# A change to a kernel

A Trainium2 kernel in raw Bass. Each change is traced through the code before it is run; then its result is given, and at the end why.

## The inputs

From the reference program:

~~~python
D_MODEL = 1024
BATCH = 1
SEQ = 1024
DEPTH = 1
CHUNK = 64
MEM_LEN = 256
D_MIX = D_MODEL
D_A = D_MIX // 2
A_GROUPS = 4
A_CH = D_A // A_GROUPS
A_BLOCK = 128
D_B = D_MIX - D_A
B_HEADS = 8
B_HEAD_DIM = D_B // B_HEADS
B_LEFT_CHUNKS = 8
B_BAND = (B_LEFT_CHUNKS + 1) * CHUNK
REL_CLIP = 128
X_HEADS = 4
X_HEAD_DIM = D_MODEL // X_HEADS
PEER_HEADS = 8
PEER_KEYS = 128
PEER_EXPERTS = PEER_KEYS * PEER_KEYS
PEER_D_KEY = 256
PEER_HALF = PEER_D_KEY // 2
PEER_TOPK = 16
PEER_TOKEN_BLOCK = 128
N_IN = 2 * D_A + 3 * D_B
DN_ALPHA = (2.0 * DEPTH) ** 0.25
DN_BETA = (8.0 * DEPTH) ** -0.25
LN_EPS = 1e-5
kernel_name = "hybrid_gmlp_chunkattn_peer_deepnorm"
_drawn_inputs = setup_inputs
def setup_inputs(seed: int = 0) -> dict:
    key = jax.random.key(seed)
    ks = jax.random.split(key, 32)
    f32 = jnp.float32
    nrm = lambda k, shp, sc: jax.random.normal(k, shp, f32) * sc
    gain = lambda k, shp: 1.0 + 0.05 * jax.random.normal(k, shp, f32)
    L = DEPTH
    return {
        "x": nrm(ks[0], (BATCH, SEQ, D_MODEL), 1.0),
        "mem": nrm(ks[1], (BATCH, MEM_LEN, D_MODEL), 1.0),
        "ln_in_g": gain(ks[2], (D_MODEL,)),
        "ln_in_b": nrm(ks[3], (D_MODEL,), 0.05),
        "w_in": nrm(ks[4], (L, D_MODEL, N_IN), D_MODEL ** -0.5),
        "gate_ln_g": gain(ks[5], (L, D_A)),
        "gate_ln_b": nrm(ks[6], (L, D_A), 0.05),
        "w_sp": nrm(ks[7], (L, A_GROUPS, A_BLOCK, A_BLOCK), A_BLOCK ** -0.5),
        "b_sp": gain(ks[8], (L, A_GROUPS, A_BLOCK)),
        "rel_bias": nrm(ks[9], (L, B_HEADS, 2 * REL_CLIP + 1), 0.1),
        "w_out": nrm(ks[10], (L, D_MIX, D_MODEL), DN_BETA * D_MIX ** -0.5),
        "ln1_g": gain(ks[11], (L, D_MODEL)),
        "ln1_b": nrm(ks[12], (L, D_MODEL), 0.05),
        "w_xq": nrm(ks[13], (L, D_MODEL, D_MODEL), D_MODEL ** -0.5),
        "w_xk": nrm(ks[14], (L, D_MODEL, D_MODEL), D_MODEL ** -0.5),
        "w_xv": nrm(ks[15], (L, D_MODEL, D_MODEL), DN_BETA * D_MODEL ** -0.5),
        "w_xo": nrm(ks[16], (L, D_MODEL, D_MODEL), DN_BETA * D_MODEL ** -0.5),
        "ln2_g": gain(ks[17], (L, D_MODEL)),
        "ln2_b": nrm(ks[18], (L, D_MODEL), 0.05),
        "w_pq": nrm(ks[19], (L, D_MODEL, PEER_HEADS * PEER_D_KEY), D_MODEL ** -0.5),
        "sub_keys": nrm(ks[20], (L, PEER_HEADS, 2, PEER_KEYS, PEER_HALF), PEER_HALF ** -0.5),
        "expert_u": nrm(ks[21], (L, PEER_EXPERTS, D_MODEL), D_MODEL ** -0.5),
        "expert_v": nrm(ks[22], (L, PEER_EXPERTS, D_MODEL), DN_BETA),
        "ln3_g": gain(ks[23], (L, D_MODEL)),
        "ln3_b": nrm(ks[24], (L, D_MODEL), 0.05),
    }
def setup_inputs(seed=0):
    import zlib
    import numpy as np
    out = dict(_drawn_inputs(seed))
    spreads = {}
    factors = {'rel_bias': 4.103}
    for name, (base, spread) in spreads.items():
        noise = np.random.default_rng([zlib.crc32(name.encode()), seed]).standard_normal(out[name].shape)
        drawn = base * np.exp(spread * noise) if base else spread * noise
        out[name] = __import__('jax').numpy.asarray(drawn.astype(out[name].dtype))
    for name, factor in factors.items():
        out[name] = (out[name] * factor).astype(out[name].dtype)
    return out
~~~

## The kernel

This version passes the check below. Parts that the changes do not touch are left out, as marked.

~~~python
from contextlib import ExitStack
import concourse.bass as bass
from concourse import mybir
F32 = mybir.dt.float32
F32R = mybir.dt.float32r
BF16 = mybir.dt.bfloat16
U32 = mybir.dt.uint32
ACT = mybir.ActivationFunctionType
ALU = mybir.AluOpType
AX = mybir.AxisListType
P = 128
D = 1024
T = 1024
KT = D // P
TT = T // P
HALF = 512
# ... lines 17 to 20 left out
B_HEADS = 8
B_HD = D_B // B_HEADS
BAND = 8 * CHUNK
SPAN = BAND + P
# ... lines 25 to 34 left out
GBLK = 64
ALPHA = 2.0 ** 0.25
EPS = 1e-5
MASKED = -1e30
LOWEST = -3.4e38
def layer_program(nc, x, mem, ln_in_g, ln_in_b, w_in, gate_ln_g, gate_ln_b, w_sp, b_sp, rel_bias, w_out,
# ... lines 41 to 45 left out
    h0_d = dram("h0_d", [T, D])
    h1_d = dram("h1_d", [T, D])
    h2_d = dram("h2_d", [T, D])
# ... lines 49 to 56 left out
    act_d = dram("act_d", [P, P, T // 2])
    gate_d = dram("gate_d", [T // 2 // GBLK, P, P, GBLK])
    stage_sems = []
    def sem(name):
        stage_sems.append(nc.alloc_semaphore(name=name))
        return stage_sems[-1]
# ... lines 63 to 67 left out
        def sb(name, shape, dt=F32):
            return stage.enter_context(nc.sbuf_tensor(name, shape, dt))
# ... lines 70 to 75 left out
        pe.matmul(ps, l_hi, r_hi, start=first, stop=False)
        pe.matmul(ps, l_hi, r_lo, start=False, stop=False)
        return pe.matmul(ps, l_lo, r_hi, start=False, stop=last)
    with top:
        tsb, _ = local(top)
# ... lines 81 to 114 left out
        class RowNorm:
# ... lines 116 to 132 left out
            def statistics(self, dve, j, x):
                i = j % 2
                for c in range(2):
                    self.link(dve, dve.bn_stats(self.stats[:, i, c, :], x[:, c * HALF:(c + 1) * HALF]))
                self.link(dve, dve.bn_aggr(self.mv[:, i, :], self.stats[:, i, :, :].rearrange("p a b -> p (a b)")))
                dve.tensor_scalar(self.var[:, i:i + 1], self.mv[:, i, 1:2], EPS, None, ALU.add).then_inc(self.var_done, 1)
            def square_root(self, act, j):
                i = j % 2
                act.wait_ge(self.var_done, j + 1)
                act.activation(self.root[:, i:i + 1], self.var[:, i:i + 1], ACT.Sqrt).then_inc(self.root_done, 1)
            def scale(self, dve, j):
                i = j % 2
                dve.wait_ge(self.root_done, j + 1)
                if j >= 2:
                    dve.wait_ge(self.unit_done, j - 1)
                self.link(dve, dve.reciprocal(self.rstd[:, i:i + 1], self.root[:, i:i + 1]))
                dve.tensor_scalar(self.shift[:, i:i + 1], self.mv[:, i, 0:1], self.rstd[:, i:i + 1], -1.0,
                                  ALU.mult, ALU.mult).then_inc(self.scale_done, 1)
            def normalise(self, act, j, x):
                i = j % 2
                act.wait_ge(self.scale_done, j + 1)
                act.activation(x, x, ACT.Identity, scale=self.rstd[:, i:i + 1], bias=self.shift[:, i:i + 1]).then_inc(self.unit_done, 1)
            def times_gain(self, dve, j, x):
                if j == 0:
                    dve.wait_ge(self.gb_in, 32)
                dve.wait_ge(self.unit_done, j + 1)
                dve.tensor_tensor(x, x, self.g_sb[:], ALU.mult).then_inc(self.gain_done, 1)
# ... lines 160 to 164 left out
        def norm_stage(tag, gain, bias, resid, dest, weight=None):
            ROWS = TT if weight is None else 4
# ... lines 167 to 171 left out
            row_in = [sem(f"{tag}_row_in{i}") for i in range(ROWS)]
            stored = [sem(f"{tag}_stored{i}") for i in range(ROWS)]
            mm_done, sum_done = sem(f"{tag}_mm"), sem(f"{tag}_sum")
            tr_done, hi_done, lo_done = sem(f"{tag}_tr"), sem(f"{tag}_hi"), sem(f"{tag}_lo")
            with ExitStack() as stage:
                sb, pb = local(stage)
                ln = RowNorm(tag, sb, gain, bias)
# ... lines 179 to 287 left out
        class Gating:
# ... lines 289 to 348 left out
            def vector_step(self, dve, u):
# ... lines 350 to 358 left out
                if j is not None:
# ... lines 360 to 364 left out
                    dve.tensor_scalar(self.var[:, i:i + 1], self.mv[:, i, 1:2], EPS, None, ALU.add).then_inc(self.var_done, 1)
# ... lines 366 to 369 left out
                    dve.tensor_tensor(v, v, self.b_sb[:], ALU.add).then_inc(self.vn_done, 1)
# ... lines 371 to 373 left out
                if j is not None:
                    dve.wait_ge(self.mix_done, j + 1)
                    dve.wait_ge(self.u_in[j % 2], 16 * (j // 2 + 1))
                    for g in range(A_GROUPS):
                        col = slice(g * P, (g + 1) * P)
                        dve.scalar_tensor_tensor(self.y_sb[:, j, col], self.ps_s[j % 2][:, col], self.bsp[:, g:g + 1],
                                                 self.u_sb[:, j % 2, col], ALU.add, ALU.mult).then_inc(self.y_done, 1)
# ... lines 381 to 419 left out
        def project_stage(tag, weight, blocks, gated=False):
# ... lines 421 to 424 left out
            stored = [sem(f"{tag}_stored{i}") for i in range(4)]
# ... lines 426 to 431 left out
            def out_of_psum(eng, u):
                eng.wait_ge(act_out if by_act(u) else dve_out, count(u))
            with ExitStack() as stage:
# ... lines 435 to 439 left out
                BANKS = 4 if gated else 8
                ps = [pb(f"{tag}_ps{i}", HALF) for i in range(BANKS)]
                after = range(len(units), len(units) + 3)
                with nc.Block() as block:
                    @block.sync
                    def _(sp):
# ... lines 446 to 453 left out
                        for u, (b, i) in enumerate(units):
# ... lines 455 to 458 left out
                            dest, kind, _ = blocks[b]
# ... lines 460 to 465 left out
                            sp.dma_start(to, res[:, u % 4, :]).then_inc(stored[u % 4], 16)
                        for i in range(4):
                            sp.wait_ge(stored[i], 16 * (len(units) // 4))
# ... lines 469 to 476 left out
                    def _(act):
# ... lines 478 to 485 left out
                        for u, (b, i) in enumerate(units):
                            if b + 1 < NB and i % 2 == 0:
                                split((b + 1) * PIECES + i // 2)
                            if by_act(u):
                                act.wait_ge(mm_done, u + 1)
                                if u >= 4:
                                    act.wait_ge(stored[u % 4], 16 * (u // 4))
                                act.activation(res[:, u % 4, :], ps[u % BANKS][:], ACT.Gelu).then_inc(act_out, 1)
# ... lines 494 to 500 left out
                    def _(dve):
# ... lines 502 to 508 left out
                        for u, (b, i) in enumerate(units):
                            if b + 1 < NB and i % 4 == 2:
                                split_lo((b + 1) * PIECES + i // 2)
                            if not by_act(u):
                                dve.wait_ge(mm_done, u + 1)
                                if u >= 4:
                                    dve.wait_ge(stored[u % 4], 16 * (u // 4))
                                dve.tensor_scalar(res[:, u % 4, :], ps[u % BANKS][:], blocks[b][2], None, ALU.mult).then_inc(dve_out, 1)
# ... lines 517 to 546 left out
        def attention_stage():
# ... lines 548 to 565 left out
            with ExitStack() as stage:
                sb, pb = local(stage)
                bias = sb("at_bias", [P, B_HEADS, SPAN])
# ... lines 569 to 594 left out
                with nc.Block() as block:
# ... lines 596 to 607 left out
                    def _(pool):
                        pool.wait_ge(bias_in, 16)
                        pool.memset(bias[0:CHUNK, :, 0:CHUNK], MASKED).then_inc(masked, 1)
                        pool.memset(bias[CHUNK:P, :, SPAN - CHUNK:SPAN], MASKED).then_inc(masked, 1)
# ... lines 612 to 616 left out
                    def _(act):
# ... lines 618 to 622 left out
                        for u in range(NU + 3):
# ... lines 624 to 639 left out
                            if u >= 4 and u % 2 == 0:
                                pair = (u - 4) // 2
                                act.wait_ge(pv_done, 2 * pair + 2)
                                for half in range(2):
                                    act.activation(aT_cols(aT_hi, pair, half), out_cols(pair, half), ACT.Copy).then_inc(y_hi_done, 1)
                    @block.vector
                    def _(dve):
# ... lines 647 to 652 left out
                        for u in range(NU + 3):
                            if u < NU:
# ... lines 655 to 661 left out
                                dve.tensor_tensor_reduce(out=dst, in0=src, in1=backwards(bias[:, hd, 0:nk], parts),
                                                         scale=1.0, scalar=LOWEST, op0=ALU.add, op1=ALU.max,
                                                         accum_out=top_s[:, u % 2:u % 2 + 1]).then_inc(max_done, 1)
                                dve.wait_ge(max_done, u + 1)
                                dve.tensor_scalar(neg[:, u % 2:u % 2 + 1], top_s[:, u % 2:u % 2 + 1], -1.0, None, ALU.mult).then_inc(neg_done, 1)
                            for n in range(2 * u + 2, min(2 * u + 4, QK)):
                                split(n)
                            if 1 <= u < NU + 1:
# ... lines 670 to 674 left out
                                dve.tensor_scalar(prob[:, w % 3, 0:nk], prob[:, w % 3, 0:nk], rinv[:, w % 2:w % 2 + 1], None,
                                                  ALU.mult).then_inc(norm_done, 1)
# ... lines 677 to 688 left out
                    def _(pe):
                        def scores(u):
# ... lines 691 to 696 left out
                            rows, f, tok = slice((hd % 2) * B_HD, (hd % 2 + 1) * B_HD), hd // 2, slice(n * P, (n + 1) * P)
# ... lines 698 to 733 left out
        def memory_stage(mk_hi, mk_lo, mv_hi, mv_lo):
# ... lines 735 to 741 left out
            with ExitStack() as stage:
# ... lines 743 to 748 left out
                ps = [pb(f"me_ps{i}", HALF) for i in range(4)]
# ... lines 750 to 823 left out
        def cross_stage(mk_hi, mk_lo, mv_hi, mv_lo):
# ... lines 825 to 831 left out
            with ExitStack() as stage:
# ... lines 833 to 841 left out
                with nc.Block() as block:
# ... lines 843 to 849 left out
                    def _(act):
# ... lines 851 to 865 left out
                        for j in range(TT):
# ... lines 867 to 870 left out
                            for hd in range(X_HEADS):
                                act.activation(prob[:, j % 2, hd, :], ps_s[:, hd * MEM:(hd + 1) * MEM], ACT.Exp, scale=SCALE,
                                               bias=neg[:, j % 2, hd:hd + 1], accum_out=rsum[:, j % 2, hd:hd + 1]).then_inc(exp_done, 1)
# ... lines 874 to 880 left out
                    def _(dve):
# ... lines 882 to 888 left out
                        def top(j):
# ... lines 890 to 892 left out
                            dve.tensor_scalar(neg[:, j % 2, :], topm[:, j % 2, :], -SCALE, None, ALU.mult).then_inc(neg_done, 1)
# ... lines 894 to 896 left out
                        for j in range(TT):
# ... lines 898 to 909 left out
                            dve.tensor_tensor(o_sb[:, i, :, :], ps_o[:].rearrange("p (h d) -> p h d", h=X_HEADS),
                                              rinv[:, i, :].unsqueeze(2).broadcast_to([P, X_HEADS, X_HD]), ALU.mult).then_inc(o_done, 1)
# ... lines 912 to 955 left out
        def key_score_stage():
# ... lines 957 to 962 left out
            stored = [sem(f"ks_stored{i}") for i in range(2)]
            HP, PIECES, NB = 2 * PH, 4, 4
            s_view = s_d.rearrange("(j h) t (q k) -> h q t j k", h=PH, q=2)
            with ExitStack() as stage:
# ... lines 967 to 975 left out
                with nc.Block() as block:
                    @block.sync
                    def _(sp):
# ... lines 979 to 987 left out
                        for hp in range(HP + 1):
                            if hp // 4 + 1 < NB:
                                load(PIECES + hp)
                            if hp >= 1:
                                sp.wait_ge(s_out, hp)
                                sp.dma_start(s_view[(hp - 1) // 2, (hp - 1) % 2], res[:, (hp - 1) % 2, :, :]).then_inc(stored[(hp - 1) % 2], 16)
                        for i in range(2):
                            sp.wait_ge(stored[i], 16 * (HP // 2))
# ... lines 996 to 1024 left out
                    def _(dve):
# ... lines 1026 to 1036 left out
                        def scores_out(hp):
                            dve.wait_ge(s_done, hp + 1)
                            if hp >= 2:
                                dve.wait_ge(stored[hp % 2], 16 * (hp // 2))
# ... lines 1041 to 1052 left out
                    def _(pe):
# ... lines 1054 to 1058 left out
                        def scores(hp):
# ... lines 1060 to 1064 left out
                            for j in range(TT):
                                tok = slice(j * P, (j + 1) * P)
# ... lines 1067 to 1069 left out
                        for hp in range(HP):
                            b, f = divmod(hp, 4)
                            for th in range(2):
# ... lines 1073 to 1075 left out
                                for k in range(KT):
                                    if f == 0 and th == 0 and k % 2 == 0:
                                        pe.wait_ge(lo_done[k // 2 % 2], (b * PIECES + k // 2) // 2 + 1)
                                    col, tok = slice(f * P, (f + 1) * P), slice(th * HALF, (th + 1) * HALF)
                                    last = three(pe, ps_q[u % 4][:], w_hi[:, b % 2, k, col], w_lo[:, b % 2, k, col],
                                                 aT_row(aT_hi, k, tok), aT_row(aT_lo, k, tok), k == 0, k == KT - 1)
                                last.then_inc(q_done, 1)
# ... lines 1083 to 1089 stand in the diff
            ETILES = P
            RING, EXTRA = 8, 7
            GE = 4
            GROUPS = ETILES // GE
            NBLK = DN // GBLK
            CAND = 17 * 8
            HOT_GROUP, HOT_SLOTS = 8, 2
            HOT_GROUPS = DN // HOT_GROUP
            u_rows = expert_u.rearrange("(p e) d -> e p d", e=P)
            v_rows = expert_v.rearrange("(p e) d -> e p d", e=P)
# ... lines 1100 to 1104 left out
            DOTS_A, DOTS_G, DOTS_B = 352, 64, 96
            VALS_A, VALS_G, VALS_B = P, P, 2 * P
            WEIGH_A = 60
            ranking = [unit_step(u) for u in range(UNITS)]
            dot_weight = [0 if e < FIRST_DOT else 1 if e in ranking else 3 for e in range(ETILES)]
            def dots_at(e):
                return DOTS_A * sum(dot_weight[:e + 1]) // sum(dot_weight) - DOTS_A * sum(dot_weight[:e]) // sum(dot_weight)
            def vals_by(e):
                return max(0, VALS_A // 4 * (e - WEIGH_A) // (ETILES - 1 - WEIGH_A)) * 4
            def vals_at(e):
# ... lines 1115 to 1120 stand in the diff
                for _ in range(dots_at(e)):
                    gathers.append(("u", nu))
                    nu += 1
                for _ in range(vals_at(e)):
# ... lines 1125 to 1127 left out
            for n in range(HOT_GROUPS):
                for _ in range(share(DOTS_G, HOT_GROUPS, n)):
                    gathers.append(("u", nu))
                    nu += 1
                for _ in range(4 * share(VALS_G // 4, HOT_GROUPS, n)):
# ... lines 1133 to 1143 stand in the diff
            slot, turn, last_in, prior = [], [], {}, []
            for n in range(len(gathers)):
                slot.append(n % (RING + EXTRA) if n < END_A else (n - END_A) % RING)
                prior.append(last_in.get(slot[n]))
                turn.append(1 if prior[n] is None else turn[prior[n]] + 1)
# ... lines 1149 to 1166 left out
            hidden_done, av_done, avT_done, w_done, sum_g = sem("ex_hidden"), sem("ex_av"), sem("ex_avT"), sem("ex_w"), sem("ex_sum_g")
# ... lines 1168 to 1170 left out
            a_in = [sem(f"eo_a_in{i}") for i in range(2)]
            v_in = [sem(f"eo_v_in{i}") for i in range(2)]
            g_in = [sem(f"eo_g_in{i}") for i in range(2)]
            prod, a_hi_done, a_lo_done = sem("eo_prod"), sem("eo_a_hi"), sem("eo_a_lo")
            v_hi_done, v_lo_done = sem("eo_v_hi"), sem("eo_v_lo")
# ... lines 1176 to 1182 stand in the diff
                ring = wsb("ex_ring", [P, RING, D])
                spreads = wsb("ex_w_sb", [P, 4, D])
                idx = wsb("ex_idx_sb", [P, GT, P], U32)
                idxT = wsb("ex_idxT_sb", [P, GT, P], U32)
                gw, hg = wsb("ex_gw", [P, GT, P]), wsb("ex_hg", [P, GT, P])
                hidden, av = wsb("ex_hidden_sb", [P, P]), wsb("ex_av_sb", [P, P])
                ps_v, ps_r = wpb("ex_ps_v", D), wpb("ex_ps_r", HALF)
                def rows(n):
                    return ring[:, slot[n], :] if slot[n] < RING else more[0][:, slot[n] - RING, :]
                def arrived(eng, n):
                    eng.wait_ge(ring_in[slot[n]], 16 * turn[n])
                def gather(pool, n):
                    kind, m = gathers[n]
                    j, k = divmod(m, P)
# ... lines 1197 to 1211 left out
                    pool.indirect_dma_start(rows(n), None, table, bass.IndirectOffsetOnAxis(at, 0)).then_inc(ring_in[slot[n]], 16)
                def dot(dve, m):
                    n = place["u", m]
                    j, k = divmod(m, P)
                    if m == 0:
                        dve.wait_ge(xg_in, 16)
                    arrived(dve, n)
                    u = rows(n)
                    dve.tensor_tensor_reduce(out=u, in0=u, in1=xg[:, j, :], scale=1.0, scalar=0.0, op0=ALU.mult, op1=ALU.add,
                                             accum_out=hg[:, j, k:k + 1]).then_inc(dot_done, 1)
                def values(pe, m):
                    j, k = divmod(m, P)
                    if k == 0:
                        pe.wait_ge(w_done, j + 1)
                        if j >= 1:
                            pe.wait_ge(sum_g, j)
# ... lines 1228 to 1231 left out
                    for c in range(2):
                        col = slice(c * HALF, (c + 1) * HALF)
                        for q in range(4):
                            last = pe.matmul(ps_v[32 * q:32 * q + 32, col], spreads[:, q, 31 * i + 31:31 * i + 63], rows(at[q])[:, col],
# ... lines 1236 to 1242 left out
                def weigh(dve, j):
# ... lines 1244 to 1246 left out
                    dve.tensor_tensor(av[:], hidden[:], gw[:, j, :], ALU.mult).then_inc(av_done, 1)
# ... lines 1248 to 1260 left out
                def add_residual(dve, j):
                    dve.wait_ge(val_done, P // 4 * (j + 1))
                    dve.scalar_tensor_tensor(xg[:, j, :], xg[:, j, :], ALPHA, ps_v[:], ALU.mult, ALU.add).then_inc(sum_g, 1)
                more = []
                with ExitStack() as gating:
# ... lines 1266 to 1268 left out
                    with ExitStack() as stage:
# ... lines 1270 to 1292 left out
                        with nc.Block() as block:
                            @block.sync
                            def _(sp):
# ... lines 1296 to 1309 left out
                                sp.dma_start(xg[:], resid[0:GT * P, :].rearrange("(j p) d -> p j d", p=P)).then_inc(xg_in, 16)
                                n = 4
                                for e in range(ETILES):
# ... lines 1313 to 1318 left out
                                    sp.dma_start(act_d[e, :, :], act_sb[:, e % 2, :]).then_inc(act_stored[e % 2], 16)
                                for i in range(2):
                                    sp.wait_ge(act_stored[i], 16 * (ETILES // 2))
                            @block.gpsimd
                            def _(pool):
                                pool.iota(iota[:], [[1, P]], base=0, channel_multiplier=0,
                                          allow_small_or_imprecise_dtypes=True).then_inc(iota_done, 1)
                                pool.memset(spreads[:], 0.0).then_inc(zero_done, 1)
# ... lines 1327 to 1329 left out
                            def _(act):
# ... lines 1331 to 1338 left out
                                act.activation(minus[:], ident[:], ACT.Copy, scale=-1.0).then_inc(minus_done, 1)
# ... lines 1340 to 1364 left out
                            def _(dve):
# ... lines 1366 to 1408 left out
                                def decode(j):
                                    b = j % 2
                                    flat = gi[:, b, :, :].rearrange("p h k -> p (h k)")
# ... lines 1412 to 1461 left out
                                done, at = 0, {}
# ... lines 1463 to 1489 left out
                            def _(pe):
# ... lines 1491 to 1516 left out
                                def route_transposes(j):
# ... lines 1518 to 1520 left out
                                    elif j > GT:
                                        pe.wait_ge(col_done, j - GT)
# ... lines 1523 to 1533 left out
                                done = 0
                                for e in range(ETILES):
# ... lines 1536 to 1541 left out
                                    if e == WEIGH_A - 1:
                                        pe.wait_ge(idxT_done, GT)
                                        pe.wait_ge(col_done, sum(tile_step(j) + 4 < e for j in range(GT, TT)))
# ... lines 1545 to 1551 left out
                    with ExitStack() as stage:
# ... lines 1553 to 1557 left out
                        with nc.Block() as block:
                            @block.sync
                            def _(sp):
                                for n in range(NBLK):
                                    sp.wait_ge(gate_out, PER_BLK * (n + 1))
                                    sp.dma_start(gate_d[n], gate_sb[:, n % 2, :, :]).then_inc(gate_stored[n % 2], 16)
                                for i in range(2):
                                    sp.wait_ge(gate_stored[i], 16 * (NBLK // 2))
# ... lines 1566 to 1570 left out
                            def _(act):
# ... lines 1572 to 1581 left out
                                def gates_out(b):
                                    blk, off = divmod(b, PER_BLK)
# ... lines 1584 to 1596 left out
                            def _(dve):
                                weigh(dve, 1)
                                dve.wait_ge(col_done, DT)
                                add_residual(dve, 0)
                                spread_weights(dve, 1)
                                done = DOTS_A
                                for n in range(HOT_GROUPS):
                                    s = n % HOT_SLOTS
                                    t = slice(n * HOT_GROUP, (n + 1) * HOT_GROUP)
# ... lines 1606 to 1611 left out
                                    for _ in range(share(DOTS_G, HOT_GROUPS, n)):
                                        dot(dve, done)
                                        done += 1
                                weigh(dve, 2)
                            @block.tensor
                            def _(pe):
                                weight_transpose(pe, 1)
                                done = VALS_A
                                for n in range(HOT_GROUPS):
# ... lines 1621 to 1628 left out
                                                             start=True, stop=True)
                                        last.then_inc(gate_mm, 1)
                                    for _ in range(share(VALS_G // 4, HOT_GROUPS, n)):
                                        values(pe, done)
# ... lines 1633 to 1649 stand in the diff
                        @block.sync
# ... lines 1651 to 1677 stand in the diff
                                sp.dma_start(dest[j * P:(j + 1) * P, :], whole_row(j)).then_inc(stored, 16)
                            sp.wait_ge(stored, 16 * TT)
                        @block.gpsimd
                        def _(pool):
                            for n in range(issued_by(END_G), len(gathers)):
                                gather(pool, n)
                            for j in range(TT):
                                ln.plus_bias(pool, j, whole_row(j))
                        @block.scalar
# ... lines 1687 to 1693 stand in the diff
                            for q in range(GROUPS):
                                if q >= 2:
                                    act.wait_ge(out_mm[1], 2 * (q - 1))
                                if q == VAL_TILE:
# ... lines 1698 to 1716 stand in the diff
                                dve.tensor_tensor(v_lo[:, b, x, :], v_raw(e), v_hi[:, b, x, :], ALU.subtract).then_inc(v_lo_done, 1)
                                dve.wait_ge(a_hi_done, e + 1)
                                dve.tensor_tensor(a_lo[:, b, x, :], a_raw(e), a_hi[:, b, x, :], ALU.subtract).then_inc(a_lo_done, 1)
# ... lines 1720 to 1762 stand in the diff
                            weight_transpose(pe, 2)
                            done = VALS_A + VALS_G
                            for q in range(GROUPS):
                                b = q % 2
                                pe.wait_ge(a_lo_done, GE * (q + 1))
                                pe.wait_ge(v_lo_done, GE * (q + 1))
                                if q == VAL_TILE:
                                    weight_transpose(pe, 3)
                                for t in range(DT):
                                    n = 2 * q + t // 2
                                    if n >= 1:
                                        pe.wait_ge(added[t % 2], n)
                                    tok = slice(t * P, (t + 1) * P)
                                    for c in range(2):
                                        col = slice(c * HALF, (c + 1) * HALF)
                                        for x in range(GE):
# ... lines 1779 to 1785 stand in the diff
        free_sems()
        project_stage("pin", w_in, [(u_d, "gelu", 1.0), (v_d, "gelu", 1.0), (qb_d, "feat", float(B_HD) ** -0.5),
                                    (kb_d, "feat", 1.0), (vb_d, "tok", 1.0)], gated=True)
        free_sems()
        attention_stage()
        free_sems()
        norm_stage("n1", ln1_g, ln1_b, h0_d, h1_d, weight=w_out)
        with ExitStack() as memory:
            msb, _ = local(memory)
            mk_hi, mk_lo = msb("mk_hi", [P, KT, MEM], F32R), msb("mk_lo", [P, KT, MEM], F32R)
            mv_hi, mv_lo = msb("mv_hi", [P, MT, D], F32R), msb("mv_lo", [P, MT, D], F32R)
            memory_stage(mk_hi, mk_lo, mv_hi, mv_lo)
            free_sems()
            project_stage("pxq", w_xq, [(xq_d[0:HALF, :], "feat", 1.0), (xq_d[HALF:D, :], "feat", 1.0)])
            cross_stage(mk_hi, mk_lo, mv_hi, mv_lo)
        free_sems()
        norm_stage("n2", ln2_g, ln2_b, h1_d, h2_d, weight=w_xo)
        free_sems()
# ... lines 1804 to 1810 stand in the diff
        "expert_v", "ln3_g", "ln3_b"]
def kernel(**inputs):
    import numpy as _np
    import concourse.bacc as _bacc
# ... lines 1815 to 1825 left out
    out = nc.dram_tensor("out_0", (T, D), F32, kind="ExternalOutput").ap()
    layer_program(nc, *args, out)
    r = _run(nc, [arrays], core_ids=[0])
    return r.results[0]["out_0"].reshape(1, T, D)
~~~

## The check

Each version is built for the chip and then run in the instruction-level simulator with its race detector on. The run must end, and the outputs must be finite and agree with the reference within bounds. A version can fail by a data race, a semaphore race, a deadlock, NaN or inf, wrong values, a read of memory that it has not written, or a refusal by the build. The simulator fills memory that was never written with NaN and refuses most reads of bytes that still belong to an earlier tile.

## Change 1, to the kernel above

~~~diff
--- before.py
+++ after.py
@@ -1083,7 +1083,7 @@
                             if hp >= 1:
                                 scores(hp - 1)
                         scores(HP - 1)
-        def expert_stages(gain, bias, resid, dest):
+        def expert_stages(gain, bias, resid, kept, dest):
             GT = 4
             DT = TT - GT
             DN = DT * P
@@ -1115,6 +1115,16 @@
                 return vals_by(e) - vals_by(e - 1)
             def share(total, parts, n):
                 return total * (n + 1) // parts - total * n // parts
+            LAST_VALS, LN_TILES = 112, GROUPS - 3
+            def dots_b(e):
+                return share(DOTS_B, ETILES // 2 - 4, e) if e < ETILES // 2 - 4 else 0
+            def vals_b(e):
+                half = ETILES // 2
+                if GE <= e < half:
+                    return share(P // 4, half - GE, e - GE)
+                if half + GE <= e < LAST_VALS:
+                    return share(P // 4, LAST_VALS - half - GE, e - half - GE)
+                return 0
             gathers = []
             nu = nv = 0
             for e in range(ETILES):
@@ -1133,11 +1143,11 @@
                     gathers.append(("v", nv))
                     nv += 1
             END_G = len(gathers)
-            for n in range(GE * (GROUPS + 1)):
-                for _ in range(share(DOTS_B, ETILES // 2, n) if n < ETILES // 2 else 0):
+            for e in range(ETILES + GE):
+                for _ in range(dots_b(e)):
                     gathers.append(("u", nu))
                     nu += 1
-                for _ in range(4 * share(VALS_B // 4, ETILES, n - GE) if n >= GE else 0):
+                for _ in range(4 * vals_b(e) if e < ETILES else 0):
                     gathers.append(("v", nv))
                     nv += 1
             place = {g: n for n, g in enumerate(gathers)}
@@ -1176,7 +1186,9 @@
             out_mm = [sem(f"eo_mm{i}") for i in range(2)]
             added = [sem(f"eo_added{i}") for i in range(2)]
             row_in = [sem(f"eo_row_in{i}") for i in range(DT)]
-            sum_done, stored = sem("eo_sum"), sem("eo_stored")
+            first_in = [sem(f"eo_first_in{i}") for i in range(GE)]
+            kept_out, kept_in = [[sem(f"eo_kept_{w}{i}") for i in range(2)] for w in ("out", "in")]
+            stored = sem("eo_stored")
             with ExitStack() as whole:
                 wsb, wpb = local(whole)
                 xg = wsb("ex_xg", [P, GT, D])
@@ -1633,17 +1645,27 @@
                                         done += 4
                 with ExitStack() as stage:
                     sb, pb = local(stage)
-                    ln = RowNorm("eo_ln", sb, gain, bias, rows=(spreads[:, 0, :], spreads[:, 1, :]))
+                    ln = RowNorm("eo_ln", sb, gain, bias, rows=(ring[:, 2, :], ring[:, 3, :]))
                     acc = sb("eo_acc", [P, DT, D])
-                    a_sb, v_sb, g_raw = sb("eo_a_raw", [P, 2, DN]), sb("eo_v_raw", [P, 2, D]), sb("eo_g_raw", [P, 2, NBLK, 2, GBLK])
+                    a_sb, v_sb, g_sb = sb("eo_a_raw", [P, 2, DN]), sb("eo_v_raw", [P, 2, D]), sb("eo_g_raw", [P, 2 * D])
                     a_hi, a_lo = [w[:].rearrange("p (b x) t -> p b x t", b=2) for w in (late_hi, late_lo)]
                     v_hi, v_lo = sb("eo_v_hi_sb", [P, 2, GE, D], F32R), sb("eo_v_lo_sb", [P, 2, GE, D], F32R)
                     ps = [pb(f"eo_ps{i}", D) for i in range(2)]
                     def a_raw(e):
-                        return a_sb[:, e % 2, :]
+                        return v_sb[:, e // 2, e % 2 * DN:(e % 2 + 1) * DN] if e < GE else a_sb[:, e % 2, :]
                     def v_raw(e):
-                        return v_sb[:, e % 2, :]
+                        return acc[:, e, :] if e < GE else v_sb[:, e % 2, :]
+                    def g_raw(r):
+                        flat = g_sb[:] if r % 2 == 0 else xg[:, 0:2, :].rearrange("p j d -> p (j d)")
+                        return flat.rearrange("p (n e t) -> p n e t", e=GE, t=GBLK)
+                    def loaded(eng, sems, e):
+                        if e < GE:
+                            eng.wait_ge(first_in[e], 32)
+                        else:
+                            eng.wait_ge(sems[e % 2], 16 * ((e - GE) // 2 + 1))
                     def whole_row(j):
+                        if j < 2:
+                            return ring[:, j, :]
                         return xg[:, j, :] if j < GT else acc[:, j - GT, :]
                     VAL_TILE = GROUPS // 2
                     with nc.Block() as block:
@@ -1651,27 +1673,41 @@
                         def _(sp):
                             def load_gates(r):
                                 if r >= 2:
-                                    sp.wait_ge(prod, 2 * (r - 1))
-                                sp.dma_start(g_raw[:, r % 2, :, :, :], gate_d[:, :, 2 * r:2 * r + 2, :].rearrange("n p e t -> p n e t")).then_inc(g_in[r % 2], 16)
-                            load_gates(0)
-                            load_gates(1)
-                            for e in range(ETILES):
-                                if e >= 2:
+                                    sp.wait_ge(prod, GE * (r - 1))
+                                for h in range(2):
+                                    n = slice(h * NBLK // 2, (h + 1) * NBLK // 2)
+                                    sp.dma_start(g_raw(r)[:, n, :, :], gate_d[n, :, GE * r:GE * (r + 1), :].rearrange("n p e t -> p n e t")).then_inc(g_in[r % 2], 16)
+                            for e in range(GE):
+                                sp.dma_start(v_raw(e), v_rows[e, :, :]).then_inc(first_in[e], 16)
+                                sp.dma_start(a_raw(e), act_d[e, :, :]).then_inc(first_in[e], 16)
+                                if e == 0:
+                                    load_gates(0)
+                            for j in range(2):
+                                sp.wait_ge(sum_g, j + 1)
+                                sp.dma_start(kept[j * P:(j + 1) * P, :], xg[:, j, :]).then_inc(kept_out[j], 16)
+                            for e in range(GE, ETILES):
+                                if e >= GE + 2:
                                     sp.wait_ge(a_lo_done, e - 1)
                                 sp.dma_start(a_raw(e), act_d[e, :, :]).then_inc(a_in[e % 2], 16)
-                                if e >= 2:
+                                if e < GE + 2:
+                                    sp.wait_ge(a_lo_done, 2 * (e - GE + 1))
+                                else:
                                     sp.wait_ge(v_lo_done, e - 1)
                                 sp.dma_start(v_raw(e), v_rows[e, :, :]).then_inc(v_in[e % 2], 16)
-                                if e % 2 == 0 and e >= 2 and e // 2 + 1 < ETILES // 2:
-                                    load_gates(e // 2 + 1)
-                            for t in range(DT):
-                                if t < 2:
-                                    sp.wait_ge(v_lo_done, ETILES - 1 + t)
-                                else:
-                                    sp.wait_ge(sum_done, t - 1)
-                                sp.dma_start(v_raw(t), resid[(GT + t) * P:(GT + t + 1) * P, :]).then_inc(row_in[t], 16)
-                                if t == 1:
+                                if e == GE:
+                                    for j in range(2):
+                                        sp.wait_ge(kept_out[j], 16)
+                                    load_gates(1)
+                                if e < 2 * GE:
+                                    t = e - GE
+                                    sp.wait_ge(v_lo_done, t + 1)
+                                    sp.dma_start(acc[:, t, :], resid[(GT + t) * P:(GT + t + 1) * P, :]).then_inc(row_in[t], 16)
+                                if e % GE == 2 and e // GE + 1 < GROUPS:
+                                    load_gates(e // GE + 1)
+                                if e == LAST_VALS + 2:
                                     sp.wait_ge(val_done, GT * P // 4)
+                                    for j in range(2):
+                                        sp.dma_start(whole_row(j), kept[j * P:(j + 1) * P, :]).then_inc(kept_in[j], 16)
                                     ln.load(sp)
                             for j in range(TT):
                                 sp.wait_ge(ln.ln_done, j + 1)
@@ -1687,7 +1723,7 @@
                         def _(act):
                             def split(e):
                                 b, x = e // GE % 2, e % GE
-                                act.wait_ge(v_in[e % 2], 16 * (e // 2 + 1))
+                                loaded(act, v_in, e)
                                 act.activation(v_hi[:, b, x, :], v_raw(e), ACT.Copy).then_inc(v_hi_done, 1)
                                 act.wait_ge(prod, e + 1)
                                 act.activation(a_hi[:, b, x, :], a_raw(e), ACT.Copy).then_inc(a_hi_done, 1)
@@ -1698,19 +1734,24 @@
                                     hidden_gelu(act, 3)
                                 for x in range(GE):
                                     split(q * GE + x)
-                            for j in range(TT):
+                                    if LN_TILES <= q < LN_TILES + GT // 2:
+                                        j = 2 * (q - LN_TILES) + x // 2
+                                        if x % 2 == 0:
+                                            ln.square_root(act, j)
+                                        else:
+                                            ln.normalise(act, j, whole_row(j))
+                            for j in range(GT, TT):
                                 ln.square_root(act, j)
                                 ln.normalise(act, j, whole_row(j))
                         @block.vector
                         def _(dve):
                             def multiply(e):
-                                q, x = divmod(e, GE)
-                                dve.wait_ge(a_in[e % 2], 16 * (e // 2 + 1))
-                                r = e // 2
-                                if e % 2 == 0:
-                                    dve.wait_ge(g_in[r % 2], 16 * (r // 2 + 1))
+                                r, x = divmod(e, GE)
+                                loaded(dve, a_in, e)
+                                if x == 0:
+                                    dve.wait_ge(g_in[r % 2], 32 * (r // 2 + 1))
                                 a = a_raw(e).rearrange("p (n t) -> p n t", t=GBLK)
-                                dve.tensor_tensor(a, a, g_raw[:, r % 2, :, e % 2, :], ALU.mult).then_inc(prod, 1)
+                                dve.tensor_tensor(a, a, g_raw(r)[:, :, x, :], ALU.mult).then_inc(prod, 1)
                             def low_parts(e):
                                 b, x = e // GE % 2, e % GE
                                 dve.wait_ge(v_hi_done, e + 1)
@@ -1720,43 +1761,47 @@
                             def add(q, t):
                                 dve.wait_ge(out_mm[t % 2], 2 * q + t // 2 + 1)
                                 if q == 0:
-                                    dve.tensor_copy(acc[:, t, :], ps[t % 2][:]).then_inc(added[t % 2], 1)
+                                    dve.wait_ge(row_in[t], 16)
+                                    dve.scalar_tensor_tensor(acc[:, t, :], acc[:, t, :], ALPHA, ps[t % 2][:], ALU.mult, ALU.add).then_inc(added[t % 2], 1)
                                 else:
                                     dve.tensor_tensor(acc[:, t, :], acc[:, t, :], ps[t % 2][:], ALU.add).then_inc(added[t % 2], 1)
                             done = DOTS_A + DOTS_G
                             add_residual(dve, 1)
                             spread_weights(dve, 2)
-                            for q in range(GROUPS + 1):
+                            for q in range(GROUPS):
                                 if q == VAL_TILE:
                                     weigh(dve, 3)
                                 for x in range(GE):
-                                    if q < GROUPS:
-                                        multiply(q * GE + x)
+                                    multiply(q * GE + x)
                                     if q >= 1:
                                         add(q - 1, x)
-                                    if q < GROUPS:
-                                        low_parts(q * GE + x)
-                                    if q < VAL_TILE:
-                                        for _ in range(share(DOTS_B, ETILES // 2, q * GE + x)):
-                                            dot(dve, done)
-                                            done += 1
+                                    low_parts(q * GE + x)
+                                    for _ in range(dots_b(q * GE + x)):
+                                        dot(dve, done)
+                                        done += 1
+                                    if LN_TILES <= q < LN_TILES + GT // 2:
+                                        j = 2 * (q - LN_TILES) + x // 2
+                                        if x % 2 == 0:
+                                            if j < 2:
+                                                dve.wait_ge(kept_in[j], 16)
+                                            else:
+                                                dve.wait_ge(sum_g, j + 1)
+                                            ln.statistics(dve, j, whole_row(j))
+                                        else:
+                                            ln.scale(dve, j)
+                                        if x % 2 == 0 and j >= 1:
+                                            ln.times_gain(dve, j - 1, whole_row(j - 1))
                                 if q == VAL_TILE:
                                     add_residual(dve, 2)
                                     spread_weights(dve, 3)
-                            add_residual(dve, 3)
-                            for j in range(TT):
-                                if j < GT:
-                                    dve.wait_ge(sum_g, j + 1)
-                                else:
-                                    t = j - GT
-                                    dve.wait_ge(added[t % 2], 2 * GROUPS)
-                                    dve.wait_ge(row_in[t], 16)
-                                    dve.scalar_tensor_tensor(acc[:, t, :], v_raw(t), ALPHA, acc[:, t, :], ALU.mult, ALU.add).then_inc(sum_done, 1)
-                                    dve.wait_ge(sum_done, t + 1)
-                                ln.statistics(dve, j, whole_row(j))
-                                if j >= 1:
-                                    ln.times_gain(dve, j - 1, whole_row(j - 1))
-                                ln.scale(dve, j)
+                                if q == LAST_VALS // GE:
+                                    add_residual(dve, 3)
+                            for t in range(DT):
+                                add(GROUPS - 1, t)
+                                dve.wait_ge(added[t % 2], 2 * (GROUPS - 1) + t // 2 + 1)
+                                ln.statistics(dve, GT + t, whole_row(GT + t))
+                                ln.times_gain(dve, GT + t - 1, whole_row(GT + t - 1))
+                                ln.scale(dve, GT + t)
                             ln.times_gain(dve, TT - 1, whole_row(TT - 1))
                         @block.tensor
                         def _(pe):
@@ -1779,7 +1824,7 @@
                                             last = three(pe, ps[t % 2][:, col], a_hi[:, b, x, tok], a_lo[:, b, x, tok],
                                                          v_hi[:, b, x, col], v_lo[:, b, x, col], x == 0, x == GE - 1)
                                     last.then_inc(out_mm[t % 2], 1)
-                                    for _ in range(share(VALS_B // 4, ETILES, q * GE + t)):
+                                    for _ in range(vals_b(q * GE + t)):
                                         values(pe, done)
                                         done += 4
         norm_stage("n0", ln_in_g, ln_in_b, x, h0_d)
@@ -1804,7 +1849,7 @@
         key_score_stage()
         free_sems()
         early_stack.close()
-        expert_stages(ln3_g, ln3_b, h2_d, out)
+        expert_stages(ln3_g, ln3_b, h2_d, h0_d, out)
         act_stack.close()
 _INS = ["x", "mem", "ln_in_g", "ln_in_b", "w_in", "gate_ln_g", "gate_ln_b", "w_sp", "b_sp", "rel_bias", "w_out",
         "ln1_g", "ln1_b", "w_xq", "w_xk", "w_xv", "w_xo", "ln2_g", "ln2_b", "w_pq", "sub_keys", "expert_u",
~~~

### Trace

1. Hunks in order.
- The signature gains `kept`.
- `LAST_VALS` = 112, `LN_TILES` = 32 - 3 = 29, `dots_b` and `vals_b` are new.
- The gather list now runs by `dots_b(e)` and `vals_b(e)`. The old list placed values at `n - GE`.
- Semaphores `first_in`, `kept_out`, `kept_in` are added and `sum_done` is dropped.
- The norm rows move from `spreads` to `ring` slots 2 and 3. `g_sb` becomes [P, 2048], and odd gate groups sit in `xg[:, 0:2]`. The first four a tiles sit in `v_sb`, the first four v tiles in `acc`, and final rows 0 and 1 in `ring` slots 0 and 1.
- The SP loads are rewritten.
- ACT and DVE interleave norm tiles 0 to 3 at q = 29 and 30. `add` at q = 0 folds in the residual.
- PE issues `vals_b(q * GE + t)` values.
- The call passes `h0_d` as `kept`.

2. First tiles. For e = 0..3, a lies in `v_sb[:, e // 2, e % 2 * DN ...]`, and e = 4 overwrites `v_sb[:, 0]`. SP first waits `a_lo_done` >= 2*(4-4+1) = 2, which covers e = 0 and 1; e = 5 waits for 4. From e = 6 the wait is `v_lo_done` >= 5, the count after tile 4 leaves slot 0. `first_in[e]` receives two DMAs and is waited at 32, the full sum. These reuses close.

3. `acc` holds v for e < 4, then the residual. SP waits `v_lo_done` >= t + 1 before loading `acc[:, t, :]`, and `add(0, t)` waits `row_in[t]` >= 16. The instruction has one PSUM input, `ps[t % 2][:]`, which is legal for VectorE. At q = 1, PE t = 0 waits `added[0]` >= 2, so the following DVE read of `acc` is ordered through `out_mm`.

4. Do gates in `xg[:, 0:2]` destroy live rows? `sum_g` 1 and 2 are waited before the `kept` stores, and both `kept_out` before `load_gates(1)`. Remaining dots start at m = 352 + 64 = 416, whose j is 3, so they do not read rows 0 and 1. Each gate load posts 2 x 16, matching `32 * (r // 2 + 1)`; reuse waits `prod` >= 4(r-1). Element count 8*4*64 = 2048 matches both buffers. Closed.

5. The norm at q = 29: DVE x = 0 computes statistics(0) after low_parts(116), ACT takes the root after split(116), DVE x = 1 scales, ACT normalises. At x = 2, `times_gain(0)` needs `unit_done` 1, issued at ACT's previous x. No cycle appears. `ring` slots 0 to 3 are overwritten after `val_done` >= 128, all 512 values. The last list entries are values (dots end at e = 59), so no dot still reads them.

6. The gather list is consumed by two engines at different paces. Slots after `END_A` are `(n - END_A) % RING` with `RING` = 8, so gather n takes the slot of gather n-8. The pool issues `for n in range(...): gather(pool, n)`, strictly in list order. The body of `gather` (lines 1197 to 1211) is left out, but `prior` exists to name the former tenant, which must be consumed before the slot is rewritten. Question: can a dot that PE's progress depends on be queued eight or more places behind an unconsumed value?

7. What PE needs before its values at e = 4q: at the top of group q stands `pe.wait_ge(a_lo_done, GE * (q + 1))`, then the t = 0 matmuls, then `for _ in range(vals_b(q * GE + t)): values(pe, done)`. So values at e = 4q need low_parts(4q+3). DVE runs multiply, add, low_parts, then `for _ in range(dots_b(...)): dot(dve, done)`. Reaching low_parts(4q+3) therefore requires every dot of steps up to 4q+2. The dots of 4q+1 and 4q+2 come after v(4q) in the list.

8. Values by hand. For e in 4..63, `share(32, 60, e - 4)`:
- e = 5: 32*2//60 - 32*1//60 = 1.
- e = 4 and 6: 0. The pattern is mostly every second e.
- Consecutive ones arise where the fraction wraps: e = 17, 18; then e = 32: 32*29//60 - 32*28//60 = 15 - 14 = 1, and e = 33: 32*30//60 - 15 = 1.

Dots, `share(96, 60, e)`:
- e = 32: 52 - 51 = 1.
- e = 33: 54 - 52 = 2.
- e = 34: 56 - 54 = 2.

9. Small cases first. e = 20 (q = 5, t = 0): v(20) takes relative places 0..3, u(21) two places 4 and 5, v(21) none, u(22) place 6. All are under 8, so the dots arrive. e = 17 with 18: PE at q = 4 needs dots through 18; v(17) at 0..3, u(18) at 4, 5. That also goes through.

10. Now q = 8, e = 32. Relative places in the list:
- v(32): 0, 1, 2, 3.
- u(33): 4, 5.
- v(33): 6, 7, 8, 9.
- u(34): 10, 11.

Place 8 needs the slot of place 0, a row of v(32), so the pool stops there until `values` for e = 32 has run. That needs `a_lo_done` >= 36. DVE runs low_parts(34), making the count 35, then enters its dots at step 34, and `arrived(dve, n)` waits for u(34) at place 10, which the pool has not issued. low_parts(35) stands after that dot. The result is pool waits PE, PE waits DVE, DVE waits pool.

11. Can anything loosen the loop? Extra slots 8 to 14 are used only for n < `END_A`. No other PE instruction issues v(32): it comes only from `vals_b(32)` at q = 8, t = 0. The total consumption count is fixed: values before e = 32 consume exactly the rows listed before it, and dots likewise use the same `dots_b`. Issuing some gathers early in the former block, through `issued_by(END_G)`, changes no dependency. In the old list v(e) sat GE steps later, behind the dots that PE's group needs; the new list dropped that shift while PE still trails DVE by a group.

12. The remaining timing points look sound. `add_residual(dve, 2)` at the end of q = 16 waits `val_done` 96, met by e = 63 in PE's q = 15, whose `added` values come in DVE's q = 16. `add_residual(dve, 3)` at the end of q = 28 waits 128, met at e = 111, q = 27. SP's wait at e = 114 stands after the loads those need.

13. Weighing: the new buffers are ordered by named waits, but step 10 gives a three-engine wait cycle that holds on every schedule, since each edge is in-order issue on its queue plus a semaphore. The one unseen link is the gather's wait on its former tenant; without it the overwrite would be a race instead, but `prior` points to the wait. The forecast is a hang about a quarter of the way through the last expert loop.

Verdict before the run: it deadlocks (chance of passing: 4 in 100).

### Result

The version deadlocked.

~~~text
DeadlockException: Deadlock detected!
simulate(): machine quiescent with 16 timeline(s) still parked — deadlock:
  Core 0: PL waits for PE, PE waits for DVE, DVE waits for PL.
  Core 0: PL is stuck at I-26446 (RegisterMove, just before kernel.p
~~~

## Trying a fix

Step 10 found this fault: the message's ring, PL for PE, PE for DVE and DVE for PL, is its three-way wait. PL's stop at I-26446, where the text is cut, is likely the gather at place 8. Values must again be listed GE steps later, behind the dots PE needs.

~~~diff
--- before.py
+++ after.py
@@ -1148,5 +1148,5 @@
                     gathers.append(("u", nu))
                     nu += 1
-                for _ in range(4 * vals_b(e) if e < ETILES else 0):
+                for _ in range(4 * vals_b(e - GE)):
                     gathers.append(("v", nv))
                     nv += 1
~~~

With v(e) listed after u(e + 4), a dot at step k is preceded only by values up to k - 5, which need low_parts no later than k - 2. `vals_b` returns 0 below GE and past its ends, so 256 values and 96 dots remain, and `range(ETILES + GE)` covers the shift. PE still consumes in list order. The main risk is a race in the new buffer reuse that the hang hid; its printed waits close, so a pass is likely. Chance of passing: 88 in 100.

The patched version passed the check.

The pass confirms that listing values GE steps later ends the hang, and that no fault behind it shows in this check; the patched version was not run on a chip. The patch cures the fault and adds no wait. It gives up only the earlier place of the values in the gather list. The words "must again be listed" above are too strong: a `RING` deep enough to hold the rows of step 10 through place 11 would also break that cycle, at the price of SBUF. It was not run. The change's other hunks were tested only together.

## Why change 1 failed

A row may wait for its slot only on work that can finish without that row and without any row listed behind it. The rule comes from the code: bounded slots, and in-order issue and waits on each queue. Before the change the lag `n - GE` kept it, by listing each group's values behind the dots that the group needs.

The Trainium skill gives VectorE and GPSIMD strict FIFO queues, has TensorE's matmuls start and complete in program order, and lists unsatisfiable waits as a cause of hangs, so the same cycle would hang a chip.

The trace in hindsight. The forecast was right. Step 10 decided it, from the counts of step 8; a recount gives the same values.

Step 6 rested on the left-out body of `gather`, and step 13 admitted that without a wait there the fault would be a race. The message settles it: the pool does wait for PE. Step 11's remark on `issued_by(END_G)` rested on lines not printed. Which gather the pool stood at stays unconfirmed. The trace named no second fault, and the patched version showed none in the check.

To carry over. When a list of prefetches through a bounded ring is reordered for two consumers, check that every row which one consumer's progress needs is listed ahead of each row whose consumption waits on that progress, or fewer places behind it than the ring has slots, especially when a stage lag such as `n - GE` is dropped.
